# A change to a kernel

A Trainium2 kernel in raw Bass. Each change is traced through the code before it is run; then its result is given, and at the end why.

## The inputs

From the reference program:

~~~python
D_MODEL = 1024
BATCH = 1
SEQ = 1024
DEPTH = 1
DEC_BATCH = 8
DEC_SEQ = 8
PAST_LEN = 4096
PAGE_SIZE = 128
HEAD_DIM = 64
DILATED_GROUPS = ((128, 1), (512, 4), (2048, 16))
N_GROUPS = 3
H_A = 4
H_B = 4
D_A = N_GROUPS * H_A * HEAD_DIM
D_A_OUT = H_A * HEAD_DIM
D_B = H_B * HEAD_DIM
D_FF = 2816
CONV_W = 3
ROPE_THETA = 10000.0
EPS = 1e-6
Q_BLOCK = 128
SB_BIAS_INIT = -8.0
D_IN = 3 * D_A + 3 * D_B + 2 * D_MODEL
SPLITS = (D_A, 2 * D_A, 3 * D_A, 3 * D_A + D_B, 3 * D_A + 2 * D_B, 3 * D_A + 3 * D_B)
kernel_name = "hybrid_dilated_stickbreak_decoder_step"
_drawn_inputs = setup_inputs
def setup_inputs(seed: int = 0) -> dict:
    key = jax.random.key(seed)
    ks = jax.random.split(key, 24)
    f32 = jnp.float32
    def nrm(k, shape, scale):
        return jax.random.normal(k, shape, f32) * scale
    n_pages = PAST_LEN // PAGE_SIZE
    n_used = DEC_BATCH * n_pages
    n_pool = n_used + max(1, n_used // 4)
    perm = jax.random.permutation(ks[0], n_pool)
    page_table = perm[:n_used].reshape(DEC_BATCH, n_pages).astype(jnp.int32)
    win = [min(w, PAST_LEN) for (w, _) in DILATED_GROUPS]
    return {
        "x_prompt": nrm(ks[1], (BATCH, SEQ, D_MODEL), 1.0),
        "x_sample": nrm(ks[2], (DEC_BATCH, DEC_SEQ, D_MODEL), 1.0),
        "cache_kva1": nrm(ks[3], (DEPTH, DEC_BATCH, win[0], 2, H_A, HEAD_DIM), 1.0),
        "cache_kva2": nrm(ks[4], (DEPTH, DEC_BATCH, win[1], 2, H_A, HEAD_DIM), 1.0),
        "cache_kva3": nrm(ks[5], (DEPTH, DEC_BATCH, win[2], 2, H_A, HEAD_DIM), 1.0),
        "cache_kvb": nrm(ks[6], (DEPTH, n_pool, PAGE_SIZE, 2, H_B, HEAD_DIM), 1.0),
        "cache_conv": nrm(ks[7], (DEPTH, DEC_BATCH, CONV_W - 1, 2 * D_FF), 1.0),
        "page_table": page_table,
        "norm1_g": 1.0 + nrm(ks[8], (DEPTH, D_MODEL), 0.02),
        "w_in": nrm(ks[9], (DEPTH, D_MODEL, D_IN), D_MODEL ** -0.5),
        "b_gate": nrm(ks[10], (DEPTH, 2 * D_MODEL), 0.02),
        "w_proj_a": nrm(ks[11], (DEPTH, D_A_OUT, D_MODEL), D_A_OUT ** -0.5),
        "w_proj_b": nrm(ks[12], (DEPTH, D_B, D_MODEL), D_B ** -0.5),
        "w_o": nrm(ks[13], (DEPTH, D_MODEL, D_MODEL), D_MODEL ** -0.5),
        "norm2_g": 1.0 + nrm(ks[14], (DEPTH, D_MODEL), 0.02),
        "w_up": nrm(ks[15], (DEPTH, D_MODEL, 2 * D_FF), D_MODEL ** -0.5),
        "conv_w": nrm(ks[16], (DEPTH, CONV_W, 2 * D_FF), CONV_W ** -0.5),
        "conv_b": nrm(ks[17], (DEPTH, 2 * D_FF), 0.02),
        "w_down": nrm(ks[18], (DEPTH, D_FF, D_MODEL), D_FF ** -0.5),
        "sb_bias": SB_BIAS_INIT + nrm(ks[20], (DEPTH, H_B), 0.1),
        "norm_f_g": 1.0 + nrm(ks[19], (D_MODEL,), 0.02),
    }
def setup_inputs(seed=0):
    import zlib
    import numpy as np
    out = dict(_drawn_inputs(seed))
    spreads = {}
    factors = {'cache_kvb': 25.984,
     'norm1_g': 2.986,
     'b_gate': 8.0,
     'w_proj_b': 26.384,
     'norm2_g': 2.781,
     'conv_b': 3.682,
     'sb_bias': 64.0,
     'norm_f_g': 8.059}
    for name, (base, spread) in spreads.items():
        noise = np.random.default_rng([zlib.crc32(name.encode()), seed]).standard_normal(out[name].shape)
        drawn = base * np.exp(spread * noise) if base else spread * noise
        out[name] = __import__('jax').numpy.asarray(drawn.astype(out[name].dtype))
    for name, factor in factors.items():
        out[name] = (out[name] * factor).astype(out[name].dtype)
    return out
~~~

## The kernel

This version passes the check below. Parts that the changes do not touch are left out, as marked.

~~~python
from contextlib import ExitStack, contextmanager
import concourse.bass as bass
import numpy as np
from concourse import mybir
F32 = mybir.dt.float32
F32R = mybir.dt.float32r
I32 = mybir.dt.int32
ALU = mybir.AluOpType
ACT = mybir.ActivationFunctionType
AX = mybir.AxisListType
ds = bass.ds
P = 128
D = 1024
KD = D // P
SEQ = 1024
QT = SEQ // P
NB = 8
NS = 8
SROWS = NB * NS
ROWS = SEQ + SROWS
RT = QT + 1
HD = 64
PAST = 4096
PAGE = 128
PAGES = PAST // PAGE
NPOOL = 320
FF = 2816
FT = FF // P
# ... lines 29 to 32 left out
SCALE = HD ** -0.5
BIG = -1e30
# ... lines 35 to 40 left out
NKEY = NBLK * P + 3 * NS
def past_wait(eng, K):
    eng.sem_inc(K["passed"], 1)
# ... lines 44 to 51 left out
def shape_constants():
    pos = np.concatenate([np.arange(SEQ), np.tile(PAST + np.arange(NS), NB), np.zeros(P - SROWS)]).astype(np.float32)
    half = HD // 2
# ... lines 55 to 60 left out
    mask = np.full((P, 15, P), BIG, np.float32)
    for col, (g, kt) in enumerate(attention_keys(QT - 1)):
# ... lines 63 to 66 left out
    dec = np.full((P, NKEY), BIG, np.float32)
    for blk in range(NBLK):
# ... lines 69 to 72 left out
        ok = (delta >= 0) & (delta <= w) & (delta % dil == 0)
        dec[:, blk * P:(blk + 1) * P][ok] = 0.0
    for g, dil in enumerate(DILATIONS):
        delta = q[:, None] - np.arange(NS)[None, :]
        c0 = NBLK * P + NS * g
        dec[:, c0:c0 + NS][(delta >= 0) & (delta % dil == 0)] = 0.0
    later = (a[:, None] >= a[None, :]).astype(np.float32)
    strict = np.where(a[:, None] < a[None, :], 0.0, BIG).astype(np.float32)
    strict01 = (a[:, None] < a[None, :]).astype(np.float32)
    b, j = np.arange(SROWS)[:, None] // NS, np.arange(SROWS)[:, None] % NS
# ... lines 83 to 97 stand in the diff
        self.nc, self.ctx, self.stage, self.sems = nc, ctx, stage, []
    def sb(self, name, shape, dt=F32):
        return self.ctx.enter_context(self.nc.sbuf_tensor(f"{self.stage}_{name}", shape, dt))
    def psum(self, name, cols):
        return self.ctx.enter_context(self.nc.psum_tensor(f"{self.stage}_{name}", [P, cols], F32))
    def sem(self, name):
        self.sems.append(self.nc.alloc_semaphore(f"{self.stage}_{name}"))
        return self.sems[-1]
@contextmanager
def stage(nc, name):
# ... lines 108 to 112 left out
def rms_scale(act, dve, st, part):
# ... lines 114 to 119 left out
    dve.tensor_scalar(var[:, :], ss[:, :], 1.0 / D, EPS, ALU.mult, ALU.add).then_inc(st["var_ready"], 1)
# ... lines 121 to 123 left out
    dve.tensor_tensor(t1[:, :], r[:, :], r[:, :], ALU.mult).then_inc(step, 1)
    dve.wait_ge(step, 2)
    dve.tensor_tensor(t2[:, :], t1[:, :], var[:, :], ALU.mult).then_inc(step, 1)
    dve.wait_ge(step, 3)
    dve.tensor_scalar(t1[:, :], t2[:, :], -0.5, 1.5, ALU.mult, ALU.add).then_inc(step, 1)
    dve.wait_ge(step, 4)
    dve.tensor_tensor(st["rstd"][:, :], r[:, :], t1[:, :], ALU.mult).then_inc(step, 1)
    dve.wait_ge(step, 5)
def norm_buffers(s):
    st = {n: s.sb(n, [P, RT]) for n in ("ss", "var", "std", "r", "t1", "t2", "rstd")}
    st.update({n: s.sem(n) for n in ("ss_init", "ss_ready", "var_ready", "std_ready", "chain")})
    st["junk"] = s.sb("junk", [P, D])
    return st
def sum_squares(act, st, x, x_ready=None):
    act.wait_ge(st["ss_init"], 1)
    for t in range(RT):
        n = rows_of(t)
        if x_ready is not None:
            act.wait_ge(x_ready[t // 4], 16)
# ... lines 143 to 147 left out
def norm_transpose_stage(nc, K, name, x_dram, x, gain, hT_hi, hT_lo):
    with stage(nc, name) as s:
# ... lines 150 to 179 left out
        def _(dve):
# ... lines 181 to 184 left out
            def scale(t, u):
# ... lines 186 to 206 left out
        def _(pe):
            def turn(t, u):
                n = rows_of(t)
                pe.wait_ge(xn_ready, t + 1)
                for k in range(KD):
                    last = pe.transpose(tp[:, u * D + k * P:u * D + k * P + n], xn[0:n, u, k * P:(k + 1) * P],
                                        K["ident"][0:n, 0:n])
                last.then_inc(tp_ready, 1)
# ... lines 215 to 222 left out
def in_projection_stage(nc, K, a, hT_hi, hT_lo, zs, gs):
    with stage(nc, "inp") as s:
# ... lines 225 to 234 left out
        zbank = [ps[:, (7 - j) * 512:(8 - j) * 512] for j in range(3)]
        gbank = [ps[:, 0:1536], ps[:, 1536:3072]]
        raw_in, bg_in, hi_done, lo_done = (s.sem(n) for n in ("raw_in", "bg_in", "hi_done", "lo_done"))
        z_ready, rope_parts, rope_done, copy_done = (s.sem(n) for n in ("z_ready", "rope_parts", "rope_done", "copy_done"))
# ... lines 239 to 391 left out
        for part, c0 in enumerate((KA + 256 * g, VA + 256 * g)):
# ... lines 393 to 405 left out
        mask = s.sb("mask", [P, 15 * P])
# ... lines 407 to 409 left out
        oT = s.sb("oT", [P, 2, SEQ])
        sbank, tbank, obank = s.psum("sbank", 1024), s.psum("tbank", 1024), s.psum("obank", 1024)
        row_in = [s.sem(f"row_in{h}") for h in range(2)]
        mask_in, turned, s_ready, s_done, mx_done, nm_ready, exp_done = (s.sem(n) for n in (
            "mask_in", "turned", "s_ready", "s_done", "mx_done", "nm_ready", "exp_done"))
        read_out = [s.sem("act_read_out"), s.sem("dve_read_out")]
        o_ready, rden_ready, o_done, o_stored, copied = (s.sem(n) for n in ("o_ready", "rden_ready", "o_done", "o_stored", "copied"))
# ... lines 417 to 584 left out
            def values(n, w):
                hp, _, h = UNITS[n]
                e = t_at["p", n, w]
                pe.wait_ge(read_out[e % 2], e // 2 + 1)
                for j, (g, kt) in enumerate(keys[n][4 * w:4 * w + 4]):
                    last = pe.matmul(obank[:, n % 2 * 512:n % 2 * 512 + HD], pt[:, e % 2, j * P:j * P + P],
                                     vrow[:, hp, kt, g, h * HD:h * HD + HD], start=(w == 0 and j == 0),
                                     stop=(4 * w + j == len(keys[n]) - 1))
                if w == waves[n] - 1:
                    last.then_inc(o_ready, 1)
            def turn_out(p):
                out = bank(("o", p))
                pe.wait_ge(o_done, 2 * p + 2)
                pe.transpose(out[:, 0:P], on[:, p % 2, :], K["ident"][:, :]).then_inc(turned, 1)
# ... lines 599 to 617 left out
def prompt_stick_stage(nc, K, a, zs, oTd, extra_pool):
    with stage(nc, "ps") as s:
        qrow, krow, vrow = (s.sb(n, [P, QT, 256]) for n in ("qrow", "krow", "vrow"))
        qT, kT = s.sb("qT", [P, 2, SEQ]), s.sb("kT", [P, 2, SEQ])
        bias, strict, strict01 = s.sb("bias", [P, 4]), s.sb("strict", [P, P]), s.sb("strict01", [P, P])
        z, ex, sp_, aw = s.sb("z", [P, 3, 512]), s.sb("ex", [P, 2, 512]), s.sb("sp", [P, 2, 512]), s.sb("aw", [P, 2, 512])
        carry = s.sb("carry", [P, 2, 512])
        oT = s.sb("oT", [P, 2, SEQ])
        zbank, sbank, obank, tbank = (s.psum(n, 1024) for n in ("zbank", "sbank", "obank", "tbank"))
        rows_in, small_in, turned, moved = (s.sem(n) for n in ("rows_in", "small_in", "turned", "moved"))
        z_ready, z_done, abs_done, exp_done, ln_done, soft_done, sp_done = (s.sem(n) for n in (
            "z_ready", "z_done", "abs_done", "exp_done", "ln_done", "soft_done", "sp_done"))
        zeroed, carried, sum_ready, left, d_done, a_done, o_ready, o_done, o_stored = (s.sem(n) for n in (
            "zeroed", "carried", "sum_ready", "left", "d_done", "a_done", "o_ready", "o_done", "o_stored"))
        CHAINS = [(hp, h, qc) for hp in range(2) for h in range(2) for qc in range(2)]
        STEPS = [(c, kt) for c, (_, _, qc) in enumerate(CHAINS) for kt in range(4 * qc + 3, -1, -1)]
        M = len(STEPS)
        first = [m == 0 or STEPS[m - 1][0] != STEPS[m][0] for m in range(M)]
# ... lines 636 to 655 left out
            def soft(m):
                v, u, n = m % 3, m % 2, 512 - start[m]
                act.wait_ge(z_done, m + 1)
                if m >= 2:
                    act.wait_ge(soft_done, m - 1)
                act.activation(ex[:, u, 0:n], z[:, v, 0:n], ACT.Abs).then_inc(abs_done, 1)
                act.wait_ge(abs_done, m + 1)
                act.activation(ex[:, u, 0:n], ex[:, u, 0:n], ACT.Exp, scale=-1.0).then_inc(exp_done, 1)
                act.wait_ge(exp_done, m + 1)
                act.activation(ex[:, u, 0:n], ex[:, u, 0:n], ACT.Ln, bias=1.0).then_inc(ln_done, 1)
            def weights(m):
                n = 512 - start[m]
                act.wait_ge(d_done, m + 1)
                if m >= 2:
                    act.wait_ge(o_ready, m - 1)
                act.activation(aw[:, m % 2, 0:n], z[:, m % 3, 0:n], ACT.Exp).then_inc(a_done, 1)
# ... lines 672 to 689 left out
        def _(dve):
            dve.wait_ge(small_in, 48)
            def scores(m):
                v, n = m % 3, 512 - start[m]
                hp, h, _ = CHAINS[STEPS[m][0]]
                dve.wait_ge(z_ready, m + 1)
                if m >= 3:
                    dve.wait_ge(a_done, m - 2)
                hd = 2 * hp + h
                dve.tensor_scalar(z[:, v, 0:n], zbank[:, m % 2 * 512:m % 2 * 512 + n], SCALE, bias[:, hd:hd + 1],
                                  ALU.mult, ALU.add).then_inc(z_done, 1)
            def softplus(m):
                v, u, n = m % 3, m % 2, 512 - start[m]
                dve.wait_ge(ln_done, m + 1)
                if m >= 2:
                    dve.wait_ge(sum_ready, m - 1)
                    dve.wait_ge(carried, m - 1)
                dve.scalar_tensor_tensor(out=sp_[:, u, 0:n], in0=z[:, v, 0:n], scalar=0.0, in1=ex[:, u, 0:n],
                                         op0=ALU.max, op1=ALU.add).then_inc(soft_done, 1)
                dve.wait_ge(soft_done, m + 1)
                if diagonal[m]:
                    dve.tensor_tensor(sp_[:, u, 0:P], sp_[:, u, 0:P], strict01[:, :], ALU.mult).then_inc(sp_done, 1)
                    dve.wait_ge(sp_done, diagonals[m + 1])
# ... lines 713 to 726 left out
            def exponent(m):
                v, n = m % 3, 512 - start[m]
                dve.wait_ge(sum_ready, m + 1)
                dve.tensor_tensor(z[:, v, 0:n], z[:, v, 0:n], sbank[:, m % 2 * 512:m % 2 * 512 + n],
                                  ALU.subtract).then_inc(*((left, 1) if diagonal[m] else (d_done, 1)))
                if diagonal[m]:
                    dve.wait_ge(left, diagonals[m + 1])
                    dve.tensor_tensor(z[:, v, 0:P], z[:, v, 0:P], strict[:, :], ALU.add).then_inc(d_done, 1)
# ... lines 735 to 747 left out
        def _(pe):
# ... lines 749 to 757 left out
            def scores(m):
                c, kt = STEPS[m]
                hp, h, qc = CHAINS[c]
                part = slice(h * HD, h * HD + HD)
                if m >= 2:
                    pe.wait_ge(z_done, m - 1)
                pe.matmul(zbank[:, m % 2 * 512:m % 2 * 512 + 512 - start[m]], kT[part, hp, kt * P:kt * P + P],
                          qT[part, hp, qc * 512 + start[m]:qc * 512 + 512], start=True, stop=True).then_inc(z_ready, 1)
            def sums(m):
                n = 512 - start[m]
                out = sbank[:, m % 2 * 512:m % 2 * 512 + n]
                pe.wait_ge(soft_done, m + 1)
                if diagonal[m]:
                    pe.wait_ge(sp_done, diagonals[m + 1])
                if m >= 2:
                    pe.wait_ge(d_done, m - 1)
                if first[m]:
                    pe.matmul(out, K["later"][:, :], sp_[:, m % 2, 0:n], start=True, stop=True).then_inc(sum_ready, 1)
                    return
                pe.matmul(out, K["later"][:, :], sp_[:, m % 2, 0:n], start=True, stop=False)
                pe.wait_ge(carried, m)
                pe.matmul(out, K["ones"][:, :], carry[:, m % 2, start[m]:512], start=False, stop=True).then_inc(sum_ready, 1)
            def values(m):
                c, kt = STEPS[m]
                hp, h, _ = CHAINS[c]
                part = slice(h * HD, h * HD + HD)
                if first[m] and c >= 2:
                    pe.wait_ge(o_done, c - 1)
                pe.wait_ge(a_done, m + 1)
                col = (2 * hp + h) * HD
                pe.matmul(obank[part, c % 2 * 512 + start[m]:c % 2 * 512 + 512], vrow[:, kt, col:col + HD],
                          aw[:, m % 2, 0:512 - start[m]], start=first[m], stop=last_[m],
                          skip_group_check=True).then_inc(o_ready, 1)
# ... lines 791 to 799 left out
def sample_stage(nc, K, a, zs, keep):
    new = {
        "qpad": keep.sb("qpad", [P, 8, NB, 4 * NS]),
        "kT": keep.sb("kT", [P, 8, SROWS]),
        "sp": keep.sb("sp", [SROWS, NB, 4 * NS]),
        "aw": keep.sb("aw", [SROWS, NB, 4 * NS]),
        "v": keep.sb("v", [SROWS, 256]),
        "bias": keep.sb("bias", [P, 4 * NS]),
    }
    with stage(nc, "sa") as s:
        rows = s.sb("rows", [SROWS, ZC])
        bias4, own, own01 = s.sb("bias4", [P, 4]), s.sb("own", [SROWS, NB * 32]), s.sb("own01", [SROWS, NB * 32])
        z, ex = s.sb("z", [SROWS, NB * 32]), s.sb("ex", [SROWS, NB * 32])
        banks, zbank, sbank = s.psum("banks", 1024), s.psum("zbank", 512), s.psum("sbank", 512)
        rows_in, small_in, turned, zeroed, padded, kept, chain_a, chain_d, z_ready, sum_ready, bias_done = (
# ... lines 815 to 837 left out
        def _(dve):
            dve.memset(new["qpad"][:, :, :, :], 0.0).then_inc(zeroed, 1)
            dve.wait_ge(small_in, 48)
            dve.tensor_copy(new["bias"][:, :].rearrange("p (h i) -> p h i", i=NS),
                            bias4[:, :].unsqueeze(2).to_broadcast([P, 4, NS])).then_inc(bias_done, 1)
            dve.wait_ge(zeroed, 1)
            dve.wait_ge(turned, 2)
            for j in range(8):
                for h in range(2):
                    part, c = slice(h * HD, h * HD + HD), (2 * (j % 2) + h) * NS
                    dve.tensor_copy(new["qpad"][part, j, :, c:c + NS],
                                    banks[part, j * SROWS:(j + 1) * SROWS].rearrange("p (b i) -> p b i", i=NS)).then_inc(padded, 1)
            dve.tensor_copy(new["kT"][:, :, :].rearrange("p j c -> p (j c)"), banks[:, 512:1024]).then_inc(padded, 1)
            dve.tensor_copy(new["v"][:, :], rows[:, VB:VB + 256]).then_inc(kept, 1)
            dve.wait_ge(z_ready, 1)
            dve.wait_ge(bias_done, 1)
            dve.scalar_tensor_tensor(out=z[:, :].rearrange("p (b c) -> p b c", b=NB),
                                     in0=zbank[0:SROWS, 0:wide].rearrange("p (b c) -> p b c", b=NB), scalar=SCALE,
                                     in1=new["bias"][0:SROWS, :].unsqueeze(1).to_broadcast([SROWS, NB, 32]),
                                     op0=ALU.mult, op1=ALU.add).then_inc(chain_d, 1)
            dve.wait_ge(chain_a, 3)
            dve.scalar_tensor_tensor(out=ex[:, :], in0=z[:, :], scalar=0.0, in1=ex[:, :],
                                     op0=ALU.max, op1=ALU.add).then_inc(chain_d, 1)
            dve.wait_ge(chain_d, 2)
            dve.tensor_tensor(new["sp"][:, :, :].rearrange("p b c -> p (b c)"), ex[:, :], own01[:, :], ALU.mult).then_inc(chain_d, 1)
            dve.wait_ge(sum_ready, 1)
            dve.tensor_tensor(z[:, :], z[:, :], sbank[0:SROWS, 0:wide], ALU.subtract).then_inc(chain_d, 1)
            dve.wait_ge(chain_d, 4)
            dve.tensor_tensor(z[:, :], z[:, :], own[:, :], ALU.add).then_inc(chain_d, 1)
        @block.tensor
        def _(pe):
            pe.wait_ge(rows_in, 16)
            for which in range(2):
                for j in range(8):
                    c = col[which][j]
                    last = pe.transpose(banks[:, which * 512 + j * SROWS:which * 512 + (j + 1) * SROWS],
                                        rows[:, c:c + P], K["ident"][0:SROWS, 0:SROWS])
                last.then_inc(turned, 1)
            pe.wait_ge(padded, 17)
            for hp in range(2):
                last = pe.matmul(zbank[0:SROWS, 0:wide], new["kT"][:, 6 + hp, :],
                                 new["qpad"][:, 6 + hp, :, :].rearrange("p b c -> p (b c)"), start=(hp == 0), stop=(hp == 1))
            last.then_inc(z_ready, 1)
            pe.wait_ge(chain_d, 3)
            pe.matmul(sbank[0:SROWS, 0:wide], K["later"][0:SROWS, 0:SROWS],
                      new["sp"][:, :, :].rearrange("p b c -> p (b c)"), start=True, stop=True).then_inc(sum_ready, 1)
    return new
# ... lines 885 to 1127 stand in the diff
        kv = s.sb("kv", [P, 4, NBLK, 512])
        vnew = s.sb("vnew", [3 * NS, NB, 256])
        mask = s.sb("mask", [P, NKEY])
        kt = s.sb("kt", [P, 2, 4, P])
        sc, pr, pt = s.sb("sc", [P, NKEY]), s.sb("pr", [P, NKEY]), s.sb("pt", [P, 14, P])
        mx, nm, den, rden = (s.sb(n, [P, 1]) for n in ("mx", "nm", "den", "rden"))
        out = s.sb("out", [P, 256])
        oT = s.sb("oT", [P, 2, SROWS])
        sbank, tbank, obank, xbank = s.psum("sbank", 2048), s.psum("tbank", 1024), s.psum("obank", 512), s.psum("xbank", 512)
        kv_in = [s.sem(f"kv_in{i}") for i in range(4)]
        small_in, turned, s_ready, s_done, m_done, nm_ready, exp_done = (s.sem(n) for n in (
            "small_in", "turned", "s_ready", "s_done", "m_done", "nm_ready", "exp_done"))
        moved = [s.sem("act_moved"), s.sem("dve_moved")]
        o_ready, rden_ready, o_done, x_ready, x_done, o_stored = (s.sem(n) for n in (
# ... lines 1142 to 1146 left out
        def _(sp):
            sp.dma_start(mask[:, :], a["maskd"]).then_inc(small_in, 16)
            for g in range(3):
                sp.dma_start(vnew[g * NS:(g + 1) * NS, :, :],
                             zs[SEQ:ROWS, VA + g * 256:VA + g * 256 + 256].rearrange("(b i) c -> i b c", i=NS)).then_inc(small_in, 16)
            for b in range(NB):
                q = b % 4
                if b >= 4:
                    sp.wait_ge(o_ready, 1)
# ... lines 1156 to 1158 left out
            sp.wait_ge(x_done, 8)
            sp.dma_start(oTd[:, 0:2, SEQ:ROWS], oT[:, :, :]).then_inc(o_stored, 16)
            sp.wait_ge(o_stored, 16)
        def move(eng, r, f):
            u = f % 2
            eng.wait_ge(turned, r * RF + f + 1)
            wide = 512
            if f < 4 * KF:
                if f % KF == KF - 1:
                    wide = 256
                rows, dst = slice(0, P), kt[:, u, :, :].rearrange("p j c -> p (j c)")[:, 0:wide]
                src = tbank[:, u * 512:u * 512 + wide]
            else:
                j = 4 * (f - 4 * KF)
                n = min(4, 13 - j)
                rows, dst = slice(0, P), pt[:, j:j + n, :].rearrange("p j c -> p (j c)")
                src = tbank[:, u * 512:u * 512 + n * P]
# ... lines 1176 to 1190 left out
        def _(dve):
            dve.wait_ge(small_in, 64)
            for r in range(2):
# ... lines 1194 to 1212 left out
                for hp in range(2):
                    for h in range(2):
                        part, hd = slice(h * HD, h * HD + HD), 2 * hp + h
# ... lines 1216 to 1219 left out
        def _(pe):
            pairs = [(b, 2) for b in range(0, 12, 2)] + [(BLK1, 1)]
            def group(blk):
                return 1 if blk < BLK3 else 2 if blk < BLK1 else 0
            def bank(r, f):
# ... lines 1225 to 1238 left out
            def scores(r, q, i):
# ... lines 1240 to 1258 left out
            for r in range(2):
# ... lines 1260 to 1281 left out
                for q in range(4):
                    rows = slice(C * q, C * q + C)
                    for j in range(NBLK):
                        pe.matmul(obank[rows, 0:256], pt[:, j, rows], kv[:, q, j, 256:512], start=(j == 0), stop=False,
                                  tile_position=(0, C * q))
# ... lines 1287 to 1299 left out
        oT = s.sb("oT", [P, 4, ROWS])
        o_hi, o_lo = s.sb("o_hi", [P, 4, ROWS], F32R), s.sb("o_lo", [P, 4, ROWS], F32R)
        gate = s.sb("gate", [P, 2, ROWS])
        part = s.sb("part", [P, 2, ROWS])
# ... lines 1304 to 1413 left out
def ffn_stage(nc, K, a, o, h_hi, h_lo, x2, extra_pool):
    with stage(nc, "ff") as s:
# ... lines 1416 to 1419 left out
        before = s.sb("before", [P, 2 * FT, 2 * NB])
# ... lines 1421 to 1425 left out
        small_in, up_in, dn_in = s.sem("small_in"), s.sem("up_in"), s.sem("dn_in")
# ... lines 1427 to 1519 left out
        def _(dve):
# ... lines 1521 to 1556 left out
            def add(i):
# ... lines 1558 to 1648 left out
def program(nc, a, o, scratch):
    zs, gs, oTd = scratch["zs"], scratch["gs"], scratch["oTd"]
    with ExitStack() as ctx:
        s = Store(nc, ctx, "all")
        K = {}
# ... lines 1654 to 1656 left out
        k_in, K["passed"], copied = s.sem("k_in"), s.sem("passed"), s.sem("copied")
# ... lines 1658 to 1672 left out
        with ExitStack() as c1:
            new = sample_stage(nc, K, a, zs, Store(nc, c1, "new"))
# ... lines 1675 to 1689 left out
def kernel(**inputs):
    import concourse.bacc as bacc
    from concourse.bass_utils import run_bass_kernel_spmd as run
    def arr(name):
        return np.asarray(inputs[name])
    c = np.ascontiguousarray
    feeds = {
        "x": c(np.concatenate([arr("x_prompt").reshape(SEQ, D), arr("x_sample").reshape(SROWS, D)])),
        "norm1_g": arr("norm1_g").reshape(D), "w_in": arr("w_in").reshape(D, -1),
        "b_gate": c(arr("b_gate").reshape(2 * D // P, P).T),
        "w_proj_a": arr("w_proj_a").reshape(256, D), "w_proj_b": arr("w_proj_b").reshape(256, D),
# ... lines 1701 to 1707 stand in the diff
        "cache_conv": c(arr("cache_conv").reshape(NB * 2, 2 * FT, P).transpose(2, 1, 0)),
        **shape_constants(),
    }
    outs = {
        "y": (ROWS, D), "p1": (128, 512), "p2": (512, 512), "p3": (1024, 512), "pb": (SEQ, 512),
        "s1": (NB, 128, 512), "s2": (NB, 512, 512), "s3": (NB, 2048, 512), "sb": (SROWS, 512),
        "conv": (P, 2 * FT, 2 + 2 * NB),
    }
    nc = bacc.Bacc("TRN2", target_bir_lowering=False, num_devices=1)
# ... lines 1717 to 1737 left out
~~~

## The check

Each version is built for the chip and then run in the instruction-level simulator with its race detector on. The run must end, and the outputs must be finite and agree with the reference within bounds. A version can fail by a data race, a semaphore race, a deadlock, NaN or inf, wrong values, a read of memory that it has not written, or a refusal by the build. The simulator fills memory that was never written with NaN and refuses most reads of bytes that still belong to an earlier tile.

## Change 1, to the kernel above

~~~diff
--- before.py
+++ after.py
@@ -83,15 +83,17 @@
     col = np.arange(NB * 4 * NS)[None, :]
     own = np.zeros((P, NB * 4 * NS), np.float32)
     own[:SROWS] = (b == col // (4 * NS)) & (j < col % NS)
-    segment = np.ones((P, 4 * NS, PAGES), np.float32)
-    segment[:, :, 0] = 0.0
+    group, column = a // (4 * NS), a % (4 * NS)
+    same = column[:, None] == column[None, :]
+    after = (same & (group[:, None] > group[None, :])).astype(np.float32)
+    fold = (column[:, None] == np.arange(4 * NS)[None, :]).astype(np.float32)
     c = np.ascontiguousarray
     return {
         "ident": np.eye(P, dtype=np.float32), "later": later, "ones": np.ones((P, P), np.float32),
         "own01": own, "own": np.where(own > 0, 0.0, BIG).astype(np.float32),
         "strict": strict, "strict01": strict01,
         "cos": c(cos).reshape(P, RT * HD), "sin": c(sin).reshape(P, RT * HD),
-        "maskp": mask.reshape(P, 15 * P), "maskd": dec, "segment": segment.reshape(P, 4 * NS * PAGES),
+        "maskp": mask.reshape(P, 15 * P), "maskd": dec, "after": after, "every": same.astype(np.float32), "fold": fold,
     }
 class Store:
     def __init__(self, nc, ctx, stage):
@@ -885,243 +887,239 @@
 def sample_stick_stage(nc, K, a, zs, oTd, new):
     with stage(nc, "ss") as s:
         C = 4 * NS
-        W = C * PAGES
-        SLOTS = 2 * PAGES
-        pages = s.sb("pages", [P, SLOTS, 512])
+        HALF = PAGES // 2
+        STEPS = 2 * NB
+        SLOTS = 4
+        pages = s.sb("pages", [P, SLOTS * HALF, 512])
         table = s.sb("table", [1, NB * PAGES], I32)
-        segment = s.sb("segment", [P, W])
-        kt = s.sb("kt", [P, 2, 4, P])
-        z, ex = s.sb("z", [P, 2, W]), s.sb("ex", [P, W])
-        sp_ = s.sb("sp", [P, W + 1])
-        later_pages = s.sb("later_pages", [P, W])
-        aw, awn = s.sb("aw", [P, 2, PAGES, C]), s.sb("awn", [SROWS, 2, C])
-        out = s.sb("out", [C, 256])
+        bias, fold = s.sb("bias", [P, 1]), s.sb("fold", [P, C])
+        after, every = s.sb("after", [P, P]), s.sb("every", [P, P])
+        kt = s.sb("kt", [P, 2, 4, 512])
+        z, ex, sp_ = s.sb("z", [P, 2, 512]), s.sb("ex", [P, 2, 512]), s.sb("sp", [P, 2, 512])
+        suffix, aw = s.sb("suffix", [P, 2, 512]), s.sb("aw", [P, 2, 512])
+        awT = s.sb("awT", [P, 2, 4, P])
+        spread, total, nbias = s.sb("spread", [SROWS, NB, 4, C]), s.sb("total", [P, NB]), s.sb("nbias", [P, 2])
+        out = s.sb("out", [P, 256])
         oT = s.sb("oT", [P, 2, SROWS])
-        tbank, zbank, sbank, obank, xbank = s.psum("tbank", 1024), s.psum("zbank", 1024), s.psum("sbank", 1024), s.psum("obank", 512), s.psum("xbank", 512)
-        page_in = [[s.sem(f"page_in{u}{i}") for i in range(4)] for u in range(2)]
-        table_in, segment_in, turned, z_ready, z_done, ready0 = (s.sem(n) for n in ("table_in", "segment_in", "turned", "z_ready", "z_done", "ready0"))
-        moved = [s.sem("act_moved"), s.sem("dve_moved")]
-        abs_done, exp_done, ln_done, sp_done, scanned, sum_ready, d_done, a_done = (s.sem(n) for n in (
-            "abs_done", "exp_done", "ln_done", "sp_done", "scanned", "sum_ready", "d_done", "a_done"))
-        awn_done, o_ready, o_done, x_ready, x_done, o_stored = (s.sem(n) for n in ("awn_done", "o_ready", "o_done", "x_ready", "x_done", "o_stored"))
+        tbank, zbank, obank = s.psum("tbank", 1024), s.psum("zbank", 1024), s.psum("obank", 1024)
+        abank, xbank = s.psum("abank", 512), s.psum("xbank", 512)
+        page_in = [[s.sem(f"page_in{u}{g}") for g in range(4)] for u in range(SLOTS)]
+        table_in, small_in, spread_done, total_ready, total_done = (s.sem(n) for n in (
+            "table_in", "small_in", "spread_done", "total_ready", "total_done"))
+        turned, moved = s.sem("turned"), [s.sem("act_moved"), s.sem("dve_moved")]
+        z_ready, z_done, abs_done, exp_done, ln_done, sp_done, scanned, d_done = (s.sem(n) for n in (
+            "z_ready", "z_done", "abs_done", "exp_done", "ln_done", "sp_done", "scanned", "d_done"))
+        carry_ready, nbias_done, a_done, a_turned, a_moved, v_done = (s.sem(n) for n in (
+            "carry_ready", "nbias_done", "a_done", "a_turned", "a_moved", "v_done"))
+        o_done, x_ready, x_done, o_stored = (s.sem(n) for n in ("o_done", "x_ready", "x_done", "o_stored"))
         block = s.ctx.enter_context(nc.Block())
-        def load_pages(eng, first):
-            def load(b, u):
-                for i in range(first, 4, 2):
-                    with eng.Fori(0, 8) as j:
-                        page = eng.value_load(table[0:1, ds(b * PAGES + j + 8 * i, 1)], min_val=0, max_val=NPOOL - 1)
-                        eng.dma_start(pages[:, ds(j + (u * PAGES + 8 * i), 1), :],
-                                      a["pool"][ds(page, 1), :, :].rearrange("a p c -> p a c")).then_inc(page_in[u][i], 16)
-            load(0, 0)
-            load(1, 1)
-            with eng.Fori(1, NB // 2) as i:
-                for u in range(2):
-                    eng.wait_ge(o_ready, i * 2 + u - 1)
-                    past_wait(eng, K)
-                    load(i * 2 + u, u)
+        def load_pages(eng, groups):
+            for n in range(STEPS):
+                b, first = n // 2, HALF * (1 - n % 2)
+                u = n % SLOTS
+                if n >= SLOTS:
+                    eng.wait_ge(v_done, n - SLOTS + 1)
+                for g in groups:
+                    with eng.Fori(0, 4) as j:
+                        page = eng.value_load(table[0:1, ds(j + (b * PAGES + first + 4 * g), 1)], min_val=0, max_val=NPOOL - 1)
+                        eng.dma_start(pages[:, ds(j + (u * HALF + 4 * g), 1), :],
+                                      a["pool"][ds(page, 1), :, :].rearrange("a p c -> p a c")).then_inc(page_in[u][g], 16)
         @block.sync
         def _(sp):
             sp.dma_start(table[:, :], a["page_table"]).then_inc(table_in, 16)
-            sp.dma_start(segment[:, :], a["segment"]).then_inc(segment_in, 16)
+            sp.dma_start(bias[:, :], a["stick_bias"]).then_inc(small_in, 16)
+            sp.dma_start(fold[:, :], a["fold"]).then_inc(small_in, 16)
+            sp.dma_start(after[:, :], a["after"]).then_inc(small_in, 16)
+            sp.dma_start(every[:, :], a["every"]).then_inc(small_in, 16)
             sp.wait_ge(table_in, 16)
-            load_pages(sp, 0)
+            load_pages(sp, (0, 1))
             sp.wait_ge(x_done, 4 * NB)
             sp.dma_start(oTd[:, 2:4, SEQ:ROWS], oT[:, :, :]).then_inc(o_stored, 16)
             sp.wait_ge(o_stored, 16)
         @block.gpsimd
         def _(pool):
             pool.wait_ge(table_in, 16)
-            load_pages(pool, 1)
-        def move(eng, b, e):
+            load_pages(pool, (2, 3))
+        def move(eng, n, e):
             u = e % 2
-            eng.wait_ge(turned, b * 16 + e + 1)
-            src = tbank[:, u * 512:u * 512 + 512]
+            eng.wait_ge(turned, n * 8 + e + 1)
+            if n:
+                eng.wait_ge(z_ready, n)
+            dst, src = kt[:, u, e // 2, :], tbank[:, u * 512:u * 512 + 512]
             if u == 0:
-                eng.activation(kt[:, u, :, :].rearrange("p j c -> p (j c)"), src, ACT.Copy).then_inc(moved[0], 1)
+                eng.activation(dst, src, ACT.Copy).then_inc(moved[0], 1)
             else:
-                eng.tensor_copy(kt[:, u, :, :].rearrange("p j c -> p (j c)"), src).then_inc(moved[1], 1)
+                eng.tensor_copy(dst, src).then_inc(moved[1], 1)
         @block.scalar
         def _(act):
             act.preload_act_table_set(EXP_LN)
-            def soft(b, u):
-                act.wait_ge(z_done, b * 2 + 2)
-                if not isinstance(b, int) or b >= 1:
-                    act.wait_ge(sp_done, b)
-                act.activation(ex[:, :], z[:, u, :], ACT.Abs).then_inc(abs_done, 1)
-                act.wait_ge(abs_done, b + 1)
-                act.activation(ex[:, :], ex[:, :], ACT.Exp, scale=-1.0).then_inc(exp_done, 1)
-                act.wait_ge(exp_done, b + 1)
-                act.activation(ex[:, :], ex[:, :], ACT.Ln, bias=1.0).then_inc(ln_done, 1)
-            def weights(b, u):
-                act.wait_ge(d_done, b + 1)
-                if not isinstance(b, int) or b >= 2:
-                    act.wait_ge(o_ready, b - 1)
-                act.activation(aw[:, u, :, :].rearrange("p r c -> p c r"),
-                               z[:, u, :].rearrange("p (c r) -> p c r", c=C), ACT.Exp).then_inc(a_done, 1)
-            for e in range(0, 16, 2):
+            act.wait_ge(small_in, 64)
+            for e in range(0, 8, 2):
                 move(act, 0, e)
-            soft(0, 0)
-            def sequence(b, u):
-                for e in range(0, 8, 2):
-                    move(act, b + 1, e)
-                weights(b, u)
-                for e in range(8, 16, 2):
-                    move(act, b + 1, e)
-                soft(b + 1, 1 - u)
-            sequence(0, 0)
-            with act.Fori(0, NB // 2 - 1) as i:
-                sequence(i * 2 + 1, 1)
-                sequence(i * 2 + 2, 0)
-            weights(NB - 1, 1)
+            for n in range(STEPS):
+                u, more = n % 2, n + 1 < STEPS
+                if more:
+                    move(act, n + 1, 0)
+                act.wait_ge(z_ready, n + 1)
+                if n >= 2:
+                    act.wait_ge(sp_done, n - 1)
+                act.activation(ex[:, u, :], zbank[:, u * 512:u * 512 + 512], ACT.Abs, bias=bias[:, :], scale=SCALE).then_inc(abs_done, 1)
+                if more:
+                    move(act, n + 1, 2)
+                act.wait_ge(abs_done, n + 1)
+                act.activation(ex[:, u, :], ex[:, u, :], ACT.Exp, scale=-1.0).then_inc(exp_done, 1)
+                if more:
+                    move(act, n + 1, 4)
+                act.wait_ge(exp_done, n + 1)
+                act.activation(ex[:, u, :], ex[:, u, :], ACT.Ln, bias=1.0).then_inc(ln_done, 1)
+                if more:
+                    move(act, n + 1, 6)
+                act.wait_ge(d_done, n + 1)
+                act.wait_ge(nbias_done, n + 1)
+                if n >= 2:
+                    act.wait_ge(a_turned, n - 1)
+                act.activation(aw[:, u, :], z[:, u, :], ACT.Exp, bias=nbias[:, u:u + 1]).then_inc(a_done, 1)
         @block.vector
         def _(dve):
-            dve.memset(sp_[:, 0:1], 0.0).then_inc(ready0, 1)
-            dve.wait_ge(segment_in, 16)
-            dve.wait_ge(ready0, 1)
-            def scores(b, u, half):
-                dve.wait_ge(z_ready, b * 2 + half + 1)
-                if not isinstance(b, int) or b >= 2:
-                    dve.wait_ge(a_done, b - 1)
-                r = (1 - half) * (PAGES // 2)
-                dve.scalar_tensor_tensor(
-                    out=z[:, u, :].rearrange("p (c r) -> p c r", c=C)[:, :, r:r + PAGES // 2],
-                    in0=zbank[:, half * 512:half * 512 + 512].rearrange("p (r c) -> p c r", c=C), scalar=SCALE,
-                    in1=new["bias"][:, :].unsqueeze(2).to_broadcast([P, C, PAGES // 2]),
-                    op0=ALU.mult, op1=ALU.add).then_inc(z_done, 1)
-            def softplus(b, u):
-                dve.wait_ge(ln_done, b + 1)
-                if not isinstance(b, int) or b >= 1:
-                    dve.wait_ge(sum_ready, b)
-                dve.scalar_tensor_tensor(out=sp_[:, 1:W + 1], in0=z[:, u, :], scalar=0.0, in1=ex[:, :],
-                                         op0=ALU.max, op1=ALU.add).then_inc(sp_done, 1)
-                dve.wait_ge(sp_done, b + 1)
-                dve.tensor_tensor_scan(out=later_pages[:, :], data0=sp_[:, 0:W], data1=segment[:, :], initial=0.0,
-                                       op0=ALU.add, op1=ALU.mult).then_inc(scanned, 1)
-            def exponent(b, u):
-                dve.wait_ge(sum_ready, b + 1)
-                dve.tensor_tensor(z[:, u, :], z[:, u, :], sbank[:, :], ALU.subtract).then_inc(d_done, 1)
-            def keep_new(b, u):
-                if not isinstance(b, int) or b >= 2:
-                    dve.wait_ge(o_ready, b - 1)
-                dve.tensor_copy(awn[:, u, :], new["aw"][:, ds(b, 1), :].rearrange("p a c -> p (a c)")).then_inc(awn_done, 1)
+            dve.tensor_copy(spread[:, :, :, :], new["sp"][:, :, :].unsqueeze(2).to_broadcast([SROWS, NB, 4, C])).then_inc(spread_done, 1)
+            dve.wait_ge(small_in, 64)
+            for e in range(1, 8, 2):
+                move(dve, 0, e)
+            dve.wait_ge(total_ready, 1)
+            dve.tensor_copy(total[:, :], xbank[:, 256:256 + NB]).then_inc(total_done, 1)
+            dve.wait_ge(total_done, 1)
             def read_out(b):
-                dve.wait_ge(o_ready, b + 1)
-                if not isinstance(b, int) or b >= 1:
+                dve.wait_ge(v_done, 2 * b + 2)
+                if b:
                     dve.wait_ge(x_ready, b)
-                dve.tensor_copy(out[:, :], obank[0:C, 0:256]).then_inc(o_done, 1)
+                dve.tensor_copy(out[:, :], obank[:, b % 2 * 512:b % 2 * 512 + 256]).then_inc(o_done, 1)
             def place(b):
                 dve.wait_ge(x_ready, b + 1)
                 for hp in range(2):
                     for h in range(2):
                         part, c = slice(h * HD, h * HD + HD), hp * C + (2 * hp + h) * NS
-                        dve.tensor_copy(oT[part, hp, ds(b * NS, NS)], xbank[part, c:c + NS]).then_inc(x_done, 1)
-            for half in range(2):
-                for e in range(8 * half + 1, 8 * half + 8, 2):
-                    move(dve, 0, e)
-                scores(0, 0, half)
-            def sequence(b, u, place_last=True):
-                softplus(b, u)
-                for e in range(1, 8, 2):
-                    move(dve, b + 1, e)
-                scores(b + 1, 1 - u, 0)
-                keep_new(b, u)
-                exponent(b, u)
-                if place_last:
+                        dve.tensor_copy(oT[part, hp, b * NS:b * NS + NS], xbank[part, c:c + NS]).then_inc(x_done, 1)
+            for n in range(STEPS):
+                u, more = n % 2, n + 1 < STEPS
+                b = n // 2
+                dve.wait_ge(z_ready, n + 1)
+                if n >= 2:
+                    dve.wait_ge(a_done, n - 1)
+                dve.tensor_scalar(z[:, u, :], zbank[:, u * 512:u * 512 + 512], SCALE, bias[:, :], ALU.mult, ALU.add).then_inc(z_done, 1)
+                if more:
+                    move(dve, n + 1, 1)
+                    move(dve, n + 1, 3)
+                dve.wait_ge(ln_done, n + 1)
+                dve.wait_ge(z_done, n + 1)
+                dve.scalar_tensor_tensor(out=sp_[:, u, :], in0=z[:, u, :], scalar=0.0, in1=ex[:, u, :],
+                                         op0=ALU.max, op1=ALU.add).then_inc(sp_done, 1)
+                dve.wait_ge(sp_done, n + 1)
+                if n >= 2:
+                    dve.wait_ge(carry_ready, n)
+                dve.tensor_tensor_scan(out=suffix[:, u, ::-1], data0=sp_[:, u, ::-1],
+                                       data1=K["ones"][:, 0:1].to_broadcast([P, 512]), initial=0.0,
+                                       op0=ALU.add, op1=ALU.mult).then_inc(scanned, 1)
+                if more:
+                    move(dve, n + 1, 5)
+                dve.wait_ge(scanned, n + 1)
+                dve.tensor_tensor(z[:, u, :], z[:, u, :], suffix[:, u, :], ALU.subtract).then_inc(d_done, 1)
+                if more:
+                    move(dve, n + 1, 7)
+                dve.wait_ge(carry_ready, n + 1)
+                dve.scalar_tensor_tensor(out=nbias[:, u:u + 1], in0=xbank[:, 128:129], scalar=-1.0, in1=total[:, b:b + 1],
+                                         op0=ALU.mult, op1=ALU.subtract).then_inc(nbias_done, 1)
+                if n % 2 == 1 and b:
                     place(b - 1)
-                for e in range(9, 16, 2):
-                    move(dve, b + 1, e)
-                scores(b + 1, 1 - u, 1)
-                read_out(b)
-            sequence(0, 0, False)
-            with dve.Fori(0, NB // 2 - 1) as i:
-                sequence(i * 2 + 1, 1)
-                sequence(i * 2 + 2, 0)
-            b = NB - 1
-            softplus(b, 1)
-            keep_new(b, 1)
-            exponent(b, 1)
-            place(b - 1)
-            read_out(b)
-            place(b)
+                dve.wait_ge(a_turned, n + 1)
+                if n >= 2:
+                    dve.wait_ge(v_done, n - 1)
+                dve.tensor_copy(awT[:, u, :, :].rearrange("p j c -> p (j c)"), abank[:, :]).then_inc(a_moved, 1)
+                if n % 2 == 0 and b:
+                    read_out(b - 1)
+            read_out(NB - 1)
+            place(NB - 1)
         @block.tensor
         def _(pe):
-            def turn(b, u, e):
-                if e % 4 == 0:
-                    pe.wait_ge(page_in[u][e // 4], (b - u) * 64 + 128)
-                if e >= 2 or not isinstance(b, int) or b >= 1:
-                    pe.wait_ge(moved[e % 2], b * 8 + e // 2)
+            def turn(n):
+                for e in range(8):
+                    g, hp = e // 2, e % 2
+                    i = n * 8 + e
+                    if hp == 0:
+                        pe.wait_ge(page_in[n % SLOTS][g], 64 * (n // SLOTS + 1))
+                    if i >= 2:
+                        pe.wait_ge(moved[hp], i // 2)
+                    for j in range(4):
+                        last = pe.transpose(tbank[:, hp * 512 + j * P:hp * 512 + j * P + P],
+                                            pages[:, n % SLOTS * HALF + 4 * g + j, hp * P:hp * P + P], K["ident"][:, :])
+                    last.then_inc(turned, 1)
+            def scores(n):
+                for hp in range(2):
+                    pe.wait_ge(moved[hp], 4 * n + 4)
+                if n >= 2:
+                    pe.wait_ge(abs_done, n - 1)
+                    pe.wait_ge(z_done, n - 1)
+                for hp in range(2):
+                    for g in range(4):
+                        last = pe.matmul(zbank[C * g:C * g + C, n % 2 * 512:n % 2 * 512 + 512], new["qpad"][:, 6 + hp, n // 2, :],
+                                         kt[:, hp, g, :], start=(hp == 0), stop=(hp == 1), tile_position=(0, C * g))
+                last.then_inc(z_ready, 1)
+            def carry(n):
+                pe.wait_ge(scanned, n + 1)
+                if n:
+                    pe.wait_ge(nbias_done, n)
+                late = n % 2 == 0
+                last = pe.matmul(xbank[:, 128:129], after[:, :], suffix[:, n % 2, 0:1], start=True, stop=late)
+                if not late:
+                    last = pe.matmul(xbank[:, 128:129], every[:, :], suffix[:, (n - 1) % 2, 0:1], start=False, stop=True)
+                last.then_inc(carry_ready, 1)
+            def turn_weights(n):
+                pe.wait_ge(a_done, n + 1)
+                if n:
+                    pe.wait_ge(a_moved, n)
                 for j in range(4):
-                    page, hp = 2 * e + j // 2, j % 2
-                    last = pe.transpose(tbank[:, e % 2 * 512 + j * P:e % 2 * 512 + j * P + P],
-                                        pages[:, u * PAGES + page, hp * P:hp * P + P], K["ident"][:, :])
-                last.then_inc(turned, 1)
-            def scores(b, e):
-                pe.wait_ge(moved[e % 2], b * 8 + e // 2 + 1)
-                if e % 8 == 0 and (not isinstance(b, int) or b >= 1):
-                    pe.wait_ge(z_done, b * 2 + e // 8 - 1)
+                    last = pe.transpose(abank[:, j * P:j * P + P], aw[:, n % 2, j * P:j * P + P], K["ident"][:, :])
+                last.then_inc(a_turned, 1)
+            def values(n):
+                b, late = n // 2, n % 2 == 0
+                bank = obank[:, b % 2 * 512:b % 2 * 512 + 256]
+                if late and b >= 2:
+                    pe.wait_ge(o_done, b - 1)
+                if late:
+                    pe.matmul(bank[0:C, :], new["aw"][:, b, :], new["v"][:, :], start=True, stop=False)
+                pe.wait_ge(a_moved, n + 1)
                 for j in range(4):
-                    page, hp = 2 * e + j // 2, j % 2
-                    c = e // 8 * 512 + (PAGES - 1 - page) % (PAGES // 2) * C + hp * 2 * NS
-                    last = pe.matmul(zbank[:, c:c + 2 * NS], kt[:, e % 2, j, :],
-                                     new["qpad"][:, 6 + hp, ds(b, 1), hp * 2 * NS:hp * 2 * NS + 2 * NS].rearrange("p a c -> p (a c)"),
-                                     start=True, stop=True)
-                if e % 8 == 7:
-                    last.then_inc(z_ready, 1)
-            def pages_scores(b, u, half):
-                turn(b, u, 8 * half)
-                for e in range(8 * half + 1, 8 * half + 8):
-                    turn(b, u, e)
-                    scores(b, e - 1)
-                scores(b, 8 * half + 7)
-            def sums(b):
-                pe.wait_ge(scanned, b + 1)
-                if not isinstance(b, int) or b >= 1:
-                    pe.wait_ge(d_done, b)
-                for half in range(2):
-                    part = sbank[:, half * 512:half * 512 + 512]
-                    pe.matmul(part, K["later"][:, :], sp_[:, 1 + half * 512:513 + half * 512], start=True, stop=False)
-                    pe.matmul(part, K["ones"][:, :], later_pages[:, half * 512:half * 512 + 512], start=False, stop=False)
-                    last = pe.matmul(part, K["ones"][0:SROWS, :],
-                                     new["sp"][:, ds(b, 1), half * C // 2:half * C // 2 + C // 2].rearrange(
-                                         "p a c -> p (a c)").unsqueeze(2).to_broadcast([SROWS, C // 2, PAGES]),
-                                     start=False, stop=True)
-                last.then_inc(sum_ready, 1)
+                    for g in range(4):
+                        last = pe.matmul(bank[C * g:C * g + C, :], awT[:, n % 2, j, C * g:C * g + C],
+                                         pages[:, n % SLOTS * HALF + 4 * g + j, 256:512],
+                                         start=(late and j == 0 and g > 0), stop=(not late and j == 3), tile_position=(0, C * g))
+                last.then_inc(v_done, 1)
             def turn_out(b):
                 pe.wait_ge(o_done, b + 1)
-                if not isinstance(b, int) or b >= 1:
-                    pe.wait_ge(x_done, b * 4)
-                if not isinstance(b, int):
-                    past_wait(pe, K)
+                if b:
+                    pe.wait_ge(x_done, 4 * b)
                 for hp in range(2):
-                    last = pe.transpose(xbank[:, hp * C:hp * C + C], out[:, hp * P:hp * P + P], K["ident"][0:C, 0:C])
+                    last = pe.matmul(xbank[:, hp * C:hp * C + C], out[:, hp * P:hp * P + P], fold[:, :], start=True, stop=True)
                 last.then_inc(x_ready, 1)
-            def values(b, u):
-                pe.wait_ge(a_done, b + 1)
-                pe.wait_ge(awn_done, b + 1)
-                if not isinstance(b, int) or b >= 1:
-                    pe.wait_ge(o_done, b)
-                for page in range(PAGES):
-                    pe.matmul(obank[0:C, 0:256], aw[:, u, PAGES - 1 - page, :], pages[:, u * PAGES + page, 256:512],
-                              start=(page == 0), stop=False)
-                pe.matmul(obank[0:C, 0:256], awn[:, u, :], new["v"][:, :], start=False, stop=True).then_inc(o_ready, 1)
-            pages_scores(0, 0, 0)
-            pages_scores(0, 0, 1)
-            def sequence(b, u, out_last=True):
-                pages_scores(b + 1, 1 - u, 0)
-                sums(b)
-                if out_last:
-                    turn_out(b - 1)
-                pages_scores(b + 1, 1 - u, 1)
-                values(b, u)
-            sequence(0, 0, False)
-            with pe.Fori(0, NB // 2 - 1) as i:
-                sequence(i * 2 + 1, 1)
-                sequence(i * 2 + 2, 0)
-            b = NB - 1
-            sums(b)
-            turn_out(b - 1)
-            values(b, 1)
-            turn_out(b)
+            pe.wait_ge(spread_done, 1)
+            for b in range(NB):
+                last = pe.matmul(xbank[:, 256 + b:257 + b], spread[:, b, :, :].rearrange("p g c -> p (g c)"),
+                                 K["ones"][0:SROWS, 0:1], start=True, stop=True)
+            last.then_inc(total_ready, 1)
+            pe.wait_ge(total_done, 1)
+            turn(0)
+            pe.wait_ge(small_in, 64)
+            scores(0)
+            for n in range(STEPS):
+                if n + 1 < STEPS:
+                    turn(n + 1)
+                carry(n)
+                if n + 1 < STEPS:
+                    scores(n + 1)
+                turn_weights(n)
+                if n % 2 == 1 and n >= 3:
+                    turn_out(n // 2 - 1)
+                values(n)
+            turn_out(NB - 1)
 def sample_dilated_stage(nc, K, a, zs, oTd, new):
     with stage(nc, "sd") as s:
         C = 4 * NS
@@ -1701,7 +1699,8 @@
         "w_o": arr("w_o").reshape(D, D), "norm2_g": arr("norm2_g").reshape(D), "w_up": arr("w_up").reshape(D, 2 * FF),
         "conv_w": c(arr("conv_w").reshape(3, 2 * FT, P).transpose(2, 0, 1).reshape(P, 6 * FT)),
         "conv_b": c(arr("conv_b").reshape(2 * FT, P).T),
-        "w_down": arr("w_down").reshape(FF, D), "sb_bias": arr("sb_bias").reshape(4), "norm_f_g": arr("norm_f_g"),
+        "w_down": arr("w_down").reshape(FF, D), "sb_bias": arr("sb_bias").reshape(4),
+        "stick_bias": c(np.tile(np.repeat(arr("sb_bias").reshape(4), NS), 4).reshape(P, 1)), "norm_f_g": arr("norm_f_g"),
         "page_table": arr("page_table").reshape(1, NB * PAGES),
         "cache1": arr("cache_kva1").reshape(NB, 128, 512), "cache2": arr("cache_kva2").reshape(NB, 512, 512),
         "cache3": arr("cache_kva3").reshape(NB, 2048, 512), "pool": arr("cache_kvb").reshape(NPOOL, PAGE, 512),
~~~

### Trace

1. The diff, hunk by hunk.
- `shape_constants`: `segment` goes; `after`, `every` ([128,128]) and `fold` ([128,32]) arrive.
- `sample_stick_stage` buffers: `pages` is split into 4 slots of 16 pages. `kt` grows, `z`, `ex`, `sp`, `aw` become [P,2,512], and `suffix` of that shape is new. `awT`, `spread`, `total`, `nbias`, `bias`, `fold`, `after`, `every` are new. PSUM is `tbank` 2 banks, `zbank` 2, `obank` 2, `abank` 1, `xbank` 1.
- Semaphores: `page_in[4][4]`, `small_in`, `spread_done`, `total_ready`, `total_done`, `carry_ready`, `nbias_done`, `a_turned`, `a_moved`, `v_done` are new.
- Loads, `move`, and the ScalarE, VectorE and TensorE streams: rewritten as 16 unrolled half-sequence steps.
- `kernel`: adds the `stick_bias` feed, shape [128,1].

2. Constants. Each new constant is returned under the name that its DMA reads: `a["after"]`, `a["every"]`, `a["fold"]`. `stick_bias` repeats 4 values by 8, giving 32, then tiles by 4, giving 128, as `reshape(P, 1)` needs. Four DMAs of 16 make `small_in` 64, which matches the waits for 64. Registration of the new inputs lies in left-out lines.

3. Space. PSUM columns are 1024+1024+1024+512+512 = 4096 fp32, exactly 8 banks. The SBUF of this stage is 131072 (pages) + 1024 + 4 + 128 + 1024 + 16384 (kt) + 12288 + 8192 + 4096 + 4096 + 32 + 8 + 1024 + 512 = 179884 bytes. The `new` tiles add 13440, for 193324. That leaves 19668 below 208 KiB for K, whose full list is left out; its printed square constants take 512 bytes each. No overflow is shown.

4. Page loads. Step n uses slot n % 4. For n = 4 the wait is `eng.wait_ge(v_done, 1)`, and `values(0)` is the last reader of slot 0. Four DMAs per group add 64, and the reader waits for `64 * (n // SLOTS + 1)`: 64 at n = 0, 128 at n = 4, 256 at n = 15. A refill of a slot is issued only after `v_done`, which follows the earlier group waits, so two fills do not mix in one count. This closes.

5. Stream starts. The opening of each engine is set side by side, because each holds several waits before the step loop.
- TensorE: `pe.wait_ge(spread_done, 1)`; eight matmuls; `last.then_inc(total_ready, 1)`; `pe.wait_ge(total_done, 1)`; `turn(0)`.
- VectorE: the `spread` copy with `spread_done`; `dve.wait_ge(small_in, 64)`; `for e in range(1, 8, 2): move(dve, 0, e)`; `dve.wait_ge(total_ready, 1)`; the `total` copy with `total_done`.
- ScalarE: `small_in`, then `move(act, 0, e)` for e = 0, 2, 4, 6.

6. Question: can the first VectorE `move` finish before TensorE needs `total_done`? `move(dve, 0, 1)` executes `eng.wait_ge(turned, n * 8 + e + 1)`, which is `turned >= 2`. The only line adding to `turned` in this stage is `last.then_inc(turned, 1)` inside `turn`. The first call is `turn(0)`, after `pe.wait_ge(total_done, 1)`. The only increment of `total_done` is on VectorE's copy into `total`, after all four `move(dve, 0, e)` calls.
 - Values at the stop: `spread_done` = 1, `total_ready` = 1, `turned` = 0, `total_done` = 0.
 - VectorE needs `turned` = 2. TensorE needs `total_done` = 1. ScalarE needs `turned` = 1 and feeds neither.
 Neither stream can step past its wait, since the waits precede the missing increments in each queue's own program order. The Trainium skill's hang page names an unsatisfiable set of semaphore waits as a usual cause. The cycle does not depend on timing.

7. Could another source raise either semaphore? `turned` and `total_done` are created by `s.sem` in this stage, and the SP and Pool streams use neither. No increment exists. The cycle stands.

8. The steady loop, supposing the start were passed. At step n, TensorE's `turn(n + 1)` at e = 7 needs `moved[1]` from `move(n + 1, 5)`, issued after VectorE's scan. The scan needs `ln_done`, and ScalarE issues Ln after `move(n + 1, 4)`, whose transpose needs no VectorE move later than `move(n + 1, 1)`. `scores(n + 1)` needs moves 6 and 7, both issued before their engines wait on the carry result. No second cycle appears at n = 0, 7 or 14. The tail closes too: `read_out(7)` waits for `v_done` 16 and `x_ready` 7, and `x_done` ends at 32 = `4 * NB`.

9. `zbank`. ScalarE's Abs and VectorE's `tensor_scalar` both wait only for `z_ready >= n + 1` and then read the same `zbank` bank, with no order between them. The Trainium skill's PSUM page counts ScalarE-read with VectorE-read on one bank and quadrant as a collision. That is a possible fault, but `z_ready` first rises after `scores(0)`, which follows `turn(0)`. It is never reached.

10. `xbank`. The carry in column 128 is read before `nbias_done`. `turn_out` runs after `turn_weights(n)`, whose `a_done` follows `nbias_done`. `carry(n + 1)` waits for `scanned`, raised by a VectorE instruction behind `place`, and the skill gives VectorE a strict FIFO queue. Within this printed order the next writer follows the reader.

11. `obank` and operand form. `values(2b)` writes bank b % 2 while `read_out(b - 1)` reads the other; reuse waits for `o_done` b - 1. The four column groups start at partitions 0, 32, 64, 96, and each has its own start flag in its own quadrant. The instruction for `nbias` has one PSUM tensor input, `xbank`. Nothing here would be refused under a stated rule.

12. Weighing. The circular wait of step 6 holds on every schedule: VectorE waits for `turned` ahead of `total_done`'s producer, and TensorE waits for `total_done` ahead of `turned`'s producer. The possible `zbank` read collision lies behind it. The forecast is a deadlock at the opening of `sample_stick_stage`.

Verdict before the run: it deadlocks (chance of passing: 2 in 100).

### Result

The version deadlocked.

~~~text
DeadlockException: Deadlock detected!
simulate(): machine quiescent with 14 timeline(s) still parked — deadlock:
  Core 0: PE waits for DVE, DVE waits for PE.
  The program has branches, so an instruction said to be still to come may never run.
  Core 0: PE is stuck at I-9825 (EventSemaphore, just before kernel.py:1052): ss_total_done (Sem123) is 0 and must be >= 1. DVE I-9318 (TensorCopy, kernel.py:989) would add 1, but comes 4 instructions after I-9310, where DVE is stuck.
  Core 0: DVE is stuck at I-9310 (TensorCopy, kernel.py:952): ss_turn
~~~

## Trying a fix

Step 6 found this cycle. PE's stuck I-9825 is `pe.wait_ge(total_done, 1)`, with ss_total_done at 0. DVE's stuck I-9310 is likely the first `move(dve, 0, e)`; the message is cut at `ss_turn`. The `total` copy can precede those moves, since its inputs need only `spread_done`.

~~~diff
--- before.py
+++ after.py
@@ -984,9 +984,9 @@
             dve.tensor_copy(spread[:, :, :, :], new["sp"][:, :, :].unsqueeze(2).to_broadcast([SROWS, NB, 4, C])).then_inc(spread_done, 1)
             dve.wait_ge(small_in, 64)
-            for e in range(1, 8, 2):
-                move(dve, 0, e)
             dve.wait_ge(total_ready, 1)
             dve.tensor_copy(total[:, :], xbank[:, 256:256 + NB]).then_inc(total_done, 1)
             dve.wait_ge(total_done, 1)
+            for e in range(1, 8, 2):
+                move(dve, 0, e)
             def read_out(b):
                 dve.wait_ge(v_done, 2 * b + 2)
~~~

VectorE raises `spread_done`, TensorE raises `total_ready`, VectorE copies `total` and raises `total_done`, and only then does `turn(0)` feed the moves. No wait in that chain points back. Counts and space stay as they were. The steady loop and tail close when recounted. The remaining risks are the unordered ScalarE and VectorE reads of `zbank`, a hazard on the chip that the check may not report, and values that no run has yet compared. Chance of passing: 82 in 100.

The patched version failed with a data race.

~~~text
PsumBankConflict: PSUM bank conflict (core 0): Activation READ(ss_zbank) and the earlier DVE READ(ss_zbank) both use PSUM bank 2, partitions 0-31, and nothing orders them: the earlier instruction is DVE instruction #825 and engine Activation is only synchronized with DVE instructions through #824. Two engines may not access one 2048-byte PSUM bank within the same 32-partition quadrant at the same time, reads included and whether or not their bytes overlap (here partitions 0-127 on DVE and 0-127 on Activation): the bank is one single-ported RAM per partition and the hardware does not arbitrate. On trn2 the NEFF runs to completion and NRT reports TRAINIUM_NC_ERROR_TYPE_PSUM_COLLISION (NRT_EXEC_COMPLETED_WITH_ERR, code 1004), a colliding read can return corrupted data and a colliding Activation or DVE write is mostly dropped; measured for every pairing of a PE write, an Activation read or write and a DVE read or write in one block, clean across quadrants and across banks. Order the two with a semaphore wait, or put them on different banks. (neuron-cc's scheduler fences such pairs, in a 
~~~

### A second try, on top of the first

The first fault is gone: the opening now passes, and the `zbank` collision of step 9 shows, which the cycle had hidden. The message is cut at its end, after all names and numbers used here. It sets an Activation READ beside the earlier DVE READ #825, in bank 2, partitions 0-31; Activation knows DVE only through #824. Change 1 reads the bank twice: ScalarE's Abs and VectorE's `tensor_scalar` each wait for `z_ready` n + 1, and neither waits for the other. The waits of `scores(n)` for `abs_done` and `z_done` order only the next TensorE write. A repair can order the two reads. VectorE can wait for `abs_done` n + 1, as it needs the later `ln_done` n + 1 in the same step anyway. `tbank`, `abank`, `obank` and `xbank` have no such unordered pair.

~~~diff
--- before.py
+++ after.py
@@ -1004,4 +1004,5 @@
                 b = n // 2
                 dve.wait_ge(z_ready, n + 1)
+                dve.wait_ge(abs_done, n + 1)
                 if n >= 2:
                     dve.wait_ge(a_done, n - 1)
~~~

Abs now completes before VectorE reads the same bank. The new risk is a cycle. Before Abs of step n, ScalarE needs only `move(n + 1, 0)`, `sp_done` n - 1 and the carry results of step n - 1, all fed by work that VectorE issued earlier, so none appears. At the last step `abs_done` reaches 16, as needed. Other bank pairs are ordered through `moved`, `nbias_done`, `scanned`, `a_moved` and `o_done`. The values remain untested. Chance of passing: 83 in 100.

The patched version passed the check.

The patched version passed, so in the simulator the start, the steady loop, the tail and the values hold; it was not run on a chip. The wait cures the collision and gives up the overlap of the two `zbank` reads. Letting Abs wait for `z_done` n + 1 could serve too. The last forecast's "needs only" is false: Abs also waits for `z_ready` n + 1, behind an Exp that waits for `d_done` and `a_turned`.

## Why change 1 failed

Two rules decide the case. First, each queue keeps its waits in program order, so two engines hang when each one's awaited increment stands behind the other's wait. The code shows this and the first message confirms it. Before the change TensorE's first transposes waited for pages but for no increment from VectorE, so VectorE's first `move` call depended on no earlier copy out of PSUM. A chip would hang too (not run); the Trainium skill's page on hangs lists an unsatisfiable set of semaphore waits as a cause.

Second, two engines may not read one PSUM bank in the same quadrant at once. The rule is in the Trainium skill's PSUM page, and the second message states it again. A shared wait for the producer, here `z_ready`, orders neither reader against the other. Before the change only VectorE read `zbank`, and ScalarE's Abs took `z` from SBUF after `z_done`.

The trace in hindsight. Step 6 decided the first result, with step 5 laying out the openings. Step 9 named the second fault before any run and was right that the cycle hid it; the first try's run reached it. Its words that both "wait only for `z_ready >= n + 1`" are not exact: from n = 2 on, Abs also waits for `sp_done` n - 1 and `tensor_scalar` for `a_done` n - 1, but neither wait orders the two reads of step n. That try's forecast named it as a risk but left it in place. Steps 8, 10 and 11 were unreached in the first run; the passing run supports them, in the simulator only and for the order of the patched version. Step 2 left the input registration and step 3 the full K list to left-out lines; the build accepted both.

To carry over. When a rewrite adds a one-off handshake before a pipelined loop, write out each engine's opening waits in program order and check that the increment each awaits is not queued behind the other engine's wait. Then look behind that fault: two engines that access one PSUM bank in the same 32-partition quadrant, reads included, need an order between them, and a wait for the same producer gives none.
